# A change to a kernel

A Trainium2 kernel in Tile. Each change is traced through the code before it is run; then its result is given, and at the end why.

## The inputs

From the reference program:

~~~python
D_MODEL = 1024
BATCH = 1
SEQ = 256
DEPTH = 2
CTX_LEN = 256
GRID_W = 64
HEAD_DIM = 64
ATTN_WIDTH = D_MODEL // 2
SGU_WIDTH = D_MODEL // 4
FOURIER_WIDTH = D_MODEL // 4
MIX_WIDTH = ATTN_WIDTH + SGU_WIDTH + FOURIER_WIDTH
N_Q_HEADS = ATTN_WIDTH // HEAD_DIM
N_KV_HEADS = N_Q_HEADS // 4
KV_WIDTH = N_KV_HEADS * HEAD_DIM
SGU_HEAD_DIM = 64
N_SGU_HEADS = SGU_WIDTH // SGU_HEAD_DIM
FOURIER_GROUP_DIM = 64
N_FOURIER_GROUPS = FOURIER_WIDTH // FOURIER_GROUP_DIM
IN_WIDTH = ATTN_WIDTH + 2 * KV_WIDTH + 2 * SGU_WIDTH + FOURIER_WIDTH
Q_END = ATTN_WIDTH
K_END = Q_END + KV_WIDTH
V_END = K_END + KV_WIDTH
U_END = V_END + SGU_WIDTH
G_END = U_END + SGU_WIDTH
WINDOW = 128
BLOCK = 128
CHUNK = 128
D_FF = 4 * D_MODEL
ROPE_THETA = 10000.0
EPS = 1e-6
NEG_INF = -1e30
DEPTH_2 = 1
PLE_DIM = 256
LRU_WIDTH = D_MODEL
LRU_BLOCKS = 8
LRU_BLOCK = LRU_WIDTH // LRU_BLOCKS
CONV_WIDTH = 4
LRU_C = 8.0
LRU_A_MIN = 0.9
LRU_A_MAX = 0.999
GLA_HEADS = 4
GLA_RANK = 16
GLA_TAU = 16.0
def setup_inputs(seed=0):
    out = dict(first_inputs(seed))
    for name, value in second_inputs(seed + 1).items():
        if name != "x":
            out[name + "_2"] = value
    return out
def setup_inputs(seed=0):
    import zlib
    import numpy as np
    out = dict(_drawn_inputs(seed))
    spreads = {}
    factors = {'sink': 8.0,
     'b_sgu': 7.235,
     'g_sgu': 36.945,
     'ln2_g_2': 8.696,
     'ln2_b_2': 8.138,
     'w_ple_gate_2': 23.648,
     'b_ple_gate_2': 200.0,
     'p_2': 5.972,
     'w_ple_2': 5.931}
    for name, (base, spread) in spreads.items():
        noise = np.random.default_rng([zlib.crc32(name.encode()), seed]).standard_normal(out[name].shape)
        drawn = base * np.exp(spread * noise) if base else spread * noise
        out[name] = __import__('jax').numpy.asarray(drawn.astype(out[name].dtype))
    for name, factor in factors.items():
        out[name] = (out[name] * factor).astype(out[name].dtype)
    return out
~~~

## The kernel

This version passes the check below. Parts that the changes do not touch are left out, as marked.

~~~python
import math
from contextlib import ExitStack
import numpy as np
import concourse.bass as bass
import concourse.tile as tile
from concourse import mybir
from concourse._compat import with_exitstack
F32 = mybir.dt.float32
F32R = mybir.dt.float32r
U8 = mybir.dt.uint8
U32 = mybir.dt.uint32
I32 = mybir.dt.int32
# ... lines 13 to 16 left out
P = 128
D = 1024
S = 256
T = 512
KC = 8
NE = 32
# ... lines 23 to 100 left out
def layout(i):
# ... lines 102 to 106 left out
    A["w_ada0"] = np.ascontiguousarray(i["w_ada"][0, :, :2 * D].reshape(KC, P, 2, KC, P).transpose(3, 1, 0, 2, 4)).reshape(
# ... lines 108 to 138 left out
    w2 = i["w_in_2"][0]
    sp = np.cumsum([0, 1024, 1024, 512, 512, 1024, 1024, 16, 1024, 1024])
    seg = [w2[:, sp[n]:sp[n + 1]] for n in range(9)]
# ... lines 142 to 155 left out
    A["w_ple"] = np.ascontiguousarray(i["w_ple_2"][0].reshape(2, P, D).transpose(1, 0, 2))
# ... lines 157 to 161 left out
class Emit:
# ... lines 163 to 165 left out
    def run(self):
        with ExitStack() as top:
            tc = self.tc
            self.turn = 0
            self.w1 = self.ring(top, "w1", 4, "right")
            self.rings = [self.w1] * 4
            self.cst = top.enter_context(tc.tile_pool(name="cst", bufs=1, side="left"))
            with ExitStack() as sx:
                self.xp = sx.enter_context(tc.tile_pool(name="xp", bufs=1, side="left"))
                self.load_consts()
                with ExitStack() as s1:
                    self.tm = s1.enter_context(tc.tile_pool(name="tm1", bufs=2, side="left"))
                    self.c1 = s1.enter_context(tc.tile_pool(name="c1", bufs=1, side="left"))
                    self.yp = s1.enter_context(tc.tile_pool(name="yp", bufs=3, side="left"))
                    self.wh = s1.enter_context(tc.tile_pool(name="wh1", bufs=3, side="left"))
# ... lines 181 to 183 left out
                self.h1 = self.keep.tile([P, 2, D], F32, name="h1")
# ... lines 185 to 192 left out
                self.wh = s5.enter_context(tc.tile_pool(name="wh2", bufs=3, side="right"))
# ... lines 194 to 196 left out
            self.w2 = self.ring(top, "w2", 9, "left")
# ... lines 198 to 203 left out
            self.w3 = self.ring(top, "w3", 5, "left")
# ... lines 205 to 207 left out
            self.w4 = self.ring(top, "w4", 2, "left")
# ... lines 209 to 257 left out
    def begin(self):
        nc, A, tc = self.nc, self.A, self.tc
        with ExitStack() as s0:
# ... lines 261 to 281 left out
            def norm():
                pa = self.aux()
# ... lines 284 to 289 left out
                return self.rs(r, 1.0 / D, EPS)
            def mod(k):
# ... lines 292 to 294 left out
                nc.scalar.activation(ev[:, k % 2 * S:k % 2 * S + S], pm[:, 0:S], AF.Copy)
            def fin(k):
                e, pf = ev[:, k % 2 * S:k % 2 * S + S], self.aux()
# ... lines 298 to 308 left out
            def gemm(ms, ks):
                for k in ks:
                    for m in ms:
                        wh, wl = w[m]
                        self.mm(acc[m], wh[:, k, :], h[0][:, k, :], k == 0, False)
                        self.mm(acc[m], wh[:, k, :], h[1][:, k, :], False, False)
                        self.mm(acc[m], wl[:, k, :], h[0][:, k, :], False, k == KC - 1)
            with tc.manual_schedule():
# ... lines 317 to 324 left out
                nc.scalar.activation(R, pb, AF.Copy)
# ... lines 326 to 349 left out
                nc.scalar.activation(self.kT, acc[0], AF.Copy)
                gemm((1,), (KC - 1,))
                nc.vector.tensor_copy(vT, acc[1])
                for m in range(4):
                    gemm((2 + m,), (KC - 1,))
                    nc.scalar.activation(self.qT[:, m, :], acc[2 + m], AF.Copy)
                    if m == 0:
                        self.turned(self.kT[:, 256:512], self.aux())
# ... lines 358 to 374 left out
    def values(self, vT, pt):
        for t in range(4):
            self.tr(pt[:, t * P:t * P + P], vT[:, t * P:t * P + P])
        self.nc.vector.tensor_copy(self.vt.rearrange("p a b -> p (a b)"), pt)
# ... lines 379 to 382 left out
    def mm(self, out, lhsT, rhs, start=True, stop=True):
        self.nc.tensor.matmul(out, lhsT, rhs, start=start, stop=stop)
# ... lines 385 to 392 left out
    def aux(self):
        return self.bank("aux", 1 if self.ps.name == "ps0" else 3)
    def gbank(self):
        return self.pg.tile([P, 512], F32, tag="g", name="g")
    def slot(self, pool=None):
        if pool is None:
            pool = self.rings[self.turn % len(self.rings)]
            self.turn += 1
        return pool.tile([P, 2048], F32, tag="raw", name="raw")
    def load(self, src, pool=None, late=False):
        raw = self.slot(pool)
# ... lines 404 to 412 left out
    def halves(self, raw, cut, pools=None):
        k, n = raw.shape[1:]
        out = []
        for j in range(2):
# ... lines 417 to 421 left out
            self.nc.scalar.activation(hi, r, AF.Copy)
# ... lines 423 to 425 left out
    def split(self, f, hi, lo):
        self.nc.scalar.activation(hi, f, AF.Copy)
        self.nc.gpsimd.tensor_sub(lo, f, hi.bitcast(F32))
    def gemm_t(self, out, w, m, h, c0, c1, ks=range(KC), first=True, last=True):
        (wh, wl), (hh, hl) = w, h
        ks = list(ks)
        for i, k in enumerate(ks):
            a, b = wh[:, i, m * P:m * P + P], wl[:, i, m * P:m * P + P]
            self.mm(out, a, hh[:, k, c0:c1], first and i == 0, False)
            self.mm(out, a, hl[:, k, c0:c1], False, False)
            self.mm(out, b, hh[:, k, c0:c1], False, last and i == len(ks) - 1)
    def gemm_2(self, outs, w, h, c0, c1):
        for k in range(KC):
            for p, (wh, wl) in zip(outs, w):
                self.mm(p, wh[:, k, :], h[0][:, k, c0:c1], k == 0, False)
                self.mm(p, wh[:, k, :], h[1][:, k, c0:c1], False, False)
                self.mm(p, wl[:, k, :], h[0][:, k, c0:c1], False, k == KC - 1)
    def gemm_r(self, out, w, h, t0):
        hh, hl = h
        nk = w[0][0].shape[1]
        for j in range(2):
            wh, wl = w[j]
            for i in range(nk):
# ... lines 449 to 451 left out
                self.mm(out, a, wl[:, i, :], False, False)
# ... lines 453 to 459 left out
    def cols(self, sums, n=S):
        nt = n // P
        pa = self.aux()
# ... lines 463 to 475 left out
    def spread(self, r, pb=None):
        if pb is None:
            pb = self.aux()
# ... lines 479 to 517 left out
    def feed(self, sums, l, n, st, k, y, src, more=True):
# ... lines 519 to 526 left out
        nc.scalar.activation(y[:, k, :], src, AF.Copy, scale=gg)
# ... lines 528 to 533 left out
    def chain(self, st, y, sums, h=None, nxt=None):
# ... lines 535 to 538 left out
        ra = self.rs(c[:, 0, :], 1.0 / D, EPS)
        pb = self.spread(ra, self.aux())
        if nxt:
# ... lines 542 to 547 left out
            pc = self.spread(self.rs(v, 1.0 / D, EPS), self.aux())
# ... lines 549 to 567 left out
    def ada(self, l, *gs):
        nc = self.nc
        for g in gs:
            ps = self.bank("ada", 1)
            for k in range(KC):
# ... lines 573 to 576 left out
                if k < KC - 1:
                    yield
            ev = self.tm.tile([P, T], F32, tag="ev", name="adev", bufs=1)
            nc.scalar.activation(ev, ps, AF.Copy)
            pt = self.aux()
            for b in range(4):
                self.tr(pt[:, b * P:b * P + P], ev[:, b * P:b * P + P])
            src = pt.rearrange("p (b j r) -> p j b r", b=4, j=4)[:, :, :, 0:2]
# ... lines 585 to 590 left out
            yield
    def tick(self, n=1):
        for _ in range(n):
            next(self.todo, None)
# ... lines 595 to 600 left out
    def mixers(self, l, mx, h, m, order):
# ... lines 602 to 612 left out
        def kv():
            w = self.weight(A["w_in"][l, 0], 1)
            vT = self.tm.tile([P, T], F32, tag="ev", name="vT", bufs=1)
            for c0, c1, _ in (XS, CS):
                p = [self.bank()[:, :S] for j in range(2)]
                self.gemm_2(p, w, h, c0, c1)
                nc.scalar.activation(kT[:, c0:c1], p[0], AF.Copy)
                nc.scalar.activation(vT[:, c0:c1], p[1], AF.Copy)
            self.turned(kT[:, 256:512], self.aux())
            self.values(vT, self.aux())
        def q():
            for c in range(2):
# ... lines 625 to 629 left out
                for j in range(2):
# ... lines 631 to 635 left out
                    nc.scalar.activation(qT[:, 2 * c + j, c0:T], p, AF.Copy)
                    self.turned(qT[:, 2 * c + j, 256:512], self.aux())
# ... lines 638 to 655 left out
        def dft():
            s = self.slot()
# ... lines 658 to 694 left out
    def attend(self, mx, t, qT, kT, vt, sk, am, m):
# ... lines 696 to 700 left out
        for g in range(4):
# ... lines 702 to 728 left out
            for kv in range(2):
                pp = self.aux()
# ... lines 731 to 734 left out
                if kv == 0:
                    nc.scalar.activation(dst, src, AF.Copy)
# ... lines 737 to 740 left out
            po = self.aux()[:, 0:256]
# ... lines 742 to 745 left out
            nc.scalar.activation(mT[:, g - 1:g + 1, (t % 2) * P:(t % 2) * P + P],
                                 po.rearrange("p (g q) -> p g q", g=2), AF.Copy)
# ... lines 748 to 771 left out
    def fourier(self, st, ft, dft_s, dft_c, mT):
        nc = self.nc
        for c in range(2):
# ... lines 775 to 778 left out
            nc.scalar.activation(a, p, AF.Copy)
# ... lines 780 to 783 left out
    def merge(self, l, mT, st, h, a, b):
        nc = self.nc
        gm = self.pr("g_mix", 8, l)
        c0, c1, _ = st
# ... lines 788 to 795 left out
    def ff(self, l, streams):
# ... lines 797 to 800 left out
        with tc.tile_pool(name="ffp%d" % l, bufs=2, side="left") as fp:
# ... lines 802 to 829 left out
            def down(g, sts, last=False):
# ... lines 831 to 833 left out
                for c in range(2):
# ... lines 835 to 837 left out
                    for i in range(4):
                        p = self.bank()[:, :c1 - c0]
                        self.gemm_t(p, w[i // 2], i % 2, a, c0, c1, ks=range(4))
                        for st in sts:
# ... lines 842 to 844 left out
                            if g == 0:
                                nc.scalar.activation(o, q, AF.Copy)
                            else:
                                nc.vector.tensor_add(o, o, q)
                            if last:
# ... lines 850 to 873 left out
    def block2(self):
# ... lines 875 to 880 left out
        def b4(name, bufs=1):
# ... lines 882 to 888 left out
        proj(lambda m, p: nc.scalar.activation(q[:, m, :], p, AF.Copy, scale=128.0 ** -0.5), 2)
        pg = self.aux()
# ... lines 891 to 893 left out
        nc.scalar.activation(gl, pg[:16, :S], AF.Copy)
        for t in range(2):
            for c in range(2):
                p = self.aux()
                for b in range(4):
                    self.tr(p[:, b * P:b * P + P], x[:, 4 * c + b, t * P:t * P + P])
                nc.scalar.activation(self.h1[:, t, 512 * c:512 * c + 512], p, AF.Copy)
        xc = self.xp.tile([P, KC, S], F32, tag="x", name="xc")
        ya = self.ya = self.late.tile([P, KC, S], F32, name="ya")
        proj(lambda m, p: nc.scalar.activation(k_[:, m, :], p, AF.Copy), 2)
# ... lines 904 to 906 left out
        for hd in range(4):
            pz = self.gbank()[:, :S]
# ... lines 909 to 920 left out
        def conv(m, p):
            xp = bp.tile([P, S + 4], F32, tag="xp", name="xp", bufs=2)
            nc.gpsimd.memset(xp[:, 0:4], 0.0)
            nc.scalar.activation(xp[:, 4:], p, AF.Copy)
# ... lines 925 to 931 left out
        v = bp.tile([P, 2, D], F32, tag="b8", name="v", bufs=2)
        for c in range(4):
            w = self.weight(A["w_in2"][self.n2], 0)
            self.n2 += 1
            for t in range(2):
                p = self.bank()[:, :256]
                self.gemm_r(p, w, h, t * P)
                nc.scalar.activation(v[:, t, 256 * c:256 * c + 256], p, AF.Copy)
# ... lines 940 to 982 left out
    def ahead(self):
        w1, w2, w3, w4 = (lambda: self.w1), (lambda: self.w2), (lambda: self.w3), (lambda: self.w4)
        pools = iter([w2] * 9 + [w1] * 4 + [w3] * 5 + [w4] * 2 + [w2] * 4)
        self.W = {0: ([], []), 1: ([], [])}
        for _ in range(7):
            yield
        for e in range(2):
            for k in range(KC):
                self.W[e][0].append(self.up_chunk(NE - 1 - e, k, next(pools)()))
                yield
            for c in range(4):
                self.W[e][1].append(self.dn_chunk(NE - 1 - e, c, next(pools)()))
                yield
    def hsplit(self, name):
        return tuple(self.late.tile([P, KC, S], F32R, tag="H", name=name + e, bufs=2) for e in ("hi", "lo"))
    def block2_out(self):
# ... lines 999 to 1001 left out
        for nh in range(2):
            pt = [self.bank(), self.bank()]
            for kh in range(2):
# ... lines 1005 to 1007 left out
                for t in range(2):
                    for j in range(2):
                        for i in range(2):
                            k = 4 * kh + 2 * j + i
                            a, b = yh[:, k, t * P:t * P + P], yl[:, k, t * P:t * P + P]
                            self.mm(pt[t], a, w[j][0][:, i, :], k == 0, False)
                            self.mm(pt[t], a, w[j][1][:, i, :], False, False)
                            self.mm(pt[t], b, w[j][0][:, i, :], False, k == KC - 1)
            for t in range(2):
                d = xt[:, t, 512 * nh:512 * nh + 512]
                nc.vector.scalar_tensor_tensor(d, d, ALPHA, pt[t], op0=ALU.mult, op1=ALU.add)
    def block2_end(self):
# ... lines 1020 to 1022 left out
        next(route)
        self.pu = self.start(lambda q: self.ident[:, NE * q + NE - 1:NE * q + NE])
        g, be = self.pr("ln1_g"), self.pr("ln1_b")
        for t in range(2):
            self.norm_tok(xt[:, t, :], xt[:, t, :])
            for c in range(2):
                p = self.bank() if t else self.aux()
# ... lines 1030 to 1038 left out
        for _ in range(3):
            next(route)
# ... lines 1041 to 1051 left out
    def gla(self, b4, q, k, b64, b128, v):
# ... lines 1053 to 1063 left out
        for t in range(2):
            p = self.aux()
# ... lines 1066 to 1068 left out
        QK = [(b4("K", 4), b4("K", 4)) for _ in range(2)]
        for n, L in enumerate((128,) + LEVELS):
# ... lines 1071 to 1092 left out
            if L == 128:
                p = self.aux()
                scores(p, K, Q, 0, 1)
                nc.scalar.activation(S1.rearrange("p h i -> p (h i)"), p, AF.Copy)
                continue
            for t in range(2):
                p = self.aux()
# ... lines 1100 to 1104 left out
        for hd in range(4):
            p = self.gbank()
# ... lines 1107 to 1111 left out
            nc.scalar.activation(o[:, 2 * hd:2 * hd + 2, :].rearrange("p a b -> p (a b)"), p, AF.Copy)
# ... lines 1113 to 1124 left out
    def lru(self, b4, lw, xc, ya):
        nc, sp = self.nc, self.sp
        br, bi = self.pr("lru_b_r"), self.pr("lru_b_i")
        for half in range(2):
            r, i, a, th = b4("Q", 2), b4("K", 4), b4("Q", 2), b4("K", 4)
            for m in range(4):
                g = 4 * half + m
                p = self.gbank()
# ... lines 1133 to 1149 left out
    def decay(self):
# ... lines 1151 to 1153 left out
        e, w, w2, s, mn = (z[:, 8 * i:8 * i + 8] for i in range(5))
# ... lines 1155 to 1159 left out
        nc.vector.tensor_mul(w2, w, w)
        nc.vector.tensor_scalar(s, w2, 1.0 / 19, 1.0 / 17, op0=ALU.mult, op1=ALU.add)
        for m in (15, 13, 11, 9, 7, 5, 3, 1):
            nc.vector.tensor_mul(s, s, w2)
# ... lines 1164 to 1167 left out
    def router(self, bp, hT):
# ... lines 1169 to 1181 left out
        yield
        for t in range(2):
            pl = self.aux()[:, 0:NE]
# ... lines 1185 to 1193 left out
            yield
        pr = self.aux()
# ... lines 1196 to 1204 left out
        pc = self.aux()
# ... lines 1206 to 1208 left out
        yield
    def gates(self, mp, pt):
# ... lines 1211 to 1219 left out
        for t in range(2):
            self.tr(pt[:NE, t * P:t * P + P], G[:, t, :])
        nc.vector.tensor_copy(self.GT, pt[:NE, 0:S])
# ... lines 1223 to 1227 left out
        at, n, c8, val = z[:, 320:352], z[:, 352:384], z[:, 384:392], z[:, 392:402].rearrange("p (a b) -> p a b", b=5)
# ... lines 1229 to 1262 left out
    def start(self, sel):
        pu = [self.gbank() for g in range(2)]
# ... lines 1265 to 1268 left out
    def moe(self, st):
# ... lines 1270 to 1276 left out
        w1, w2, w3, w4 = self.w1, self.w2, self.w3, self.w4
        self.rings, self.turn = [w2] * 5 + [w1] * 4 + [w3] * 5 + [w4] * 2 + [w2] * 4, 0
        def aux():
            return ps.tile([P, 512], F32, tag="aux", name="aux", bufs=2)
# ... lines 1281 to 1285 left out
        def row(i, h):
            p = aux()
# ... lines 1288 to 1291 left out
        def gather(rk, n, out):
# ... lines 1293 to 1300 left out
            for k in range(0, KC, 2):
                p = aux()
# ... lines 1303 to 1309 left out
                yield
        def gathered(rk, n):
            out = []
            for _ in gather(rk, n, out):
                pass
            return out[0]
        def block(sets, W, sel, first=False, last=False, out=None, mid=None):
            up, dn = W
            gTs, aTs = [], []
            for rk, G, xg, o in sets:
                pu = sel if type(sel) is list else self.start(sel)
                for k in range(KC):
                    wk = up(k)
                    for g in range(2):
                        for h in range(2):
                            self.mm(pu[g][64 * h:64 * h + C, :], xg[:, k, o:o + C],
                                    wk[:, g * D + h * 512:g * D + h * 512 + 512], False, k == KC - 1)
                go = mp.tile([P, 2, 2, 64], F32, tag="go", name="go", bufs=1)
                pg = aux()
# ... lines 1329 to 1335 left out
                nc.scalar.activation(gT, pg[:, 0:S], AF.Copy)
# ... lines 1337 to 1347 left out
                nc.scalar.activation(sg, gc, AF.Sigmoid, scale=1.702)
                nc.vector.scalar_tensor_tensor(uc, uc, 1.0, gc, op0=ALU.add, op1=ALU.mult)
                nc.vector.tensor_mul(uc, uc, sg)
                if mid:
                    mid()
                p = aux()
                for c in range(4):
                    self.tr(p[:, c * P:c * P + P], uc[:, c * P:c * P + P])
                aT = mp.tile([P, 4, 2, 64], F32, tag=("aT", "gc")[len(aTs)], name="aT", bufs=1)
                nc.scalar.activation(aT.rearrange("p c h s -> p (c h s)"), p, AF.Copy)
                aTs.append(aT)
            pds = [aux() for _ in sets]
            for k in range(KC):
                wk = dn(k // 2) if k % 2 == 0 else wk
                for aT, pd in zip(aTs, pds):
                    for h in range(2):
                        self.mm(pd[64 * h:64 * h + 64, :], aT[:, k % 4, k // 4, :],
                                wk[:, (k % 2) * D + 512 * h:(k % 2) * D + 512 * h + 512], k == 0, k == KC - 1)
            for gT, pd in zip(gTs, pds):
                y = mp.tile([P, 512], F32, tag="sg", name="y", bufs=1)
                nc.vector.tensor_copy(y, pd)
                for t in range(2):
                    po = acc[t]
                    if out is not None:
                        po = [self.gbank() for h in range(2)]
                    for h in range(2):
                        self.mm(po[h], gT[64 * h:64 * h + 64, t * P:t * P + P], y[64 * h:64 * h + 64, :], first, last)
                        if out is not None:
                            d = out[:, t, 512 * h:512 * h + 512]
                            nc.vector.tensor_add(d, d, po[h])
        wg = {}
        def gates(h):
            for k in range(2):
                wg[k, h] = self.load(A["w_gate"][k, h], w1, True)
        def ahead(e):
            ev = nc.values_load(self.pi[0:1, e:e + 1], engines=[mybir.EngineType.SP], min_val=0, max_val=NE - 1)
            if e == NE - 1:
                n = len(self.rings)
                self.rings = [self.rings[(self.turn + i) % n] for i in range(n)]
                self.rings, self.turn = [r for r in self.rings if r is not w1], 0
            up = [self.up_chunk(ev, k) for k in range(KC)]
            dn = [self.dn_chunk(ev, c) for c in range(4)]
            if e == NE - 1:
                gates(0)
            W[e] = up.__getitem__, dn.__getitem__
        def rest(num_items):
            num = mc.tile([P, 4], F32, name="num")
            ctr, ei, exi, off = (num[:, i:i + 1] for i in range(4))
            w, b = mc.tile([P, NE], F32, name="wsel"), mc.tile([P, NE], F32, name="bsel")
            rg = mc.tile([P, 2, 2], F32, name="rg")
            sel = mc.tile([P, 4], F32, name="sel")
            idx = mc.tile([1, 1], I32, name="idx")
            nc.vector.memset(ctr, 0.0)
            exm = mc.tile([P, NE], F32, name="exm")
            nc.vector.tensor_copy(exm, self.ex)
            nc.vector.tensor_scalar(exm[:, BIG:BIG + 1], exm[:, BIG:BIG + 1], -1.0, None, op0=ALU.add)
            def pick(out, src):
                nc.vector.tensor_mul(b, src, w)
                nc.vector.tensor_reduce(out, b, axis=AX.X, op=ALU.add)
            def item():
                nc.vector.tensor_scalar(b, self.ex, ctr, None, op0=ALU.is_gt)
                nc.vector.scalar_tensor_tensor(w, self.cum, ctr, b, op0=ALU.is_gt, op1=ALU.subtract)
                pick(ei, self.perm)
                nc.vector.tensor_copy(idx, ei[0:1, :])
                pick(exi, exm)
                nc.vector.tensor_sub(off, ctr, exi)
                nc.vector.tensor_scalar(off, off, 1.0, float(C), op0=ALU.add, op1=ALU.mult)
                for t in range(2):
                    pick(rg[:, 0, t:t + 1], self.rk[:, t, :])
                    pick(rg[:, 1, t:t + 1], self.G[:, t, :])
                nc.vector.tensor_scalar(rg[:, 0, :], rg[:, 0, :], off, None, op0=ALU.subtract)
                for q in range(4):
                    nc.vector.tensor_scalar(sel[:, q:q + 1], ei, float(NE * q), io[:, S:S + 1], op0=ALU.add,
                                            op1=ALU.is_equal)
            item()
            with tc.For_i(0, num_items, 1):
                ev = nc.values_load(idx[0:1, 0:1], engines=[mybir.EngineType.SP], min_val=0, max_val=NE - 1)
                rk = rg[:, 0, :, None]
                block([(rk, rg[:, 1, :, None], gathered(rk, 1), 0)], (lambda k: self.up_chunk(ev, k, w2), lambda c: self.dn_chunk(ev, c, w2)),
                      lambda q: sel[:, q:q + 1], True, True, x2)
# ... lines 1428 to 1441 stand in the diff
                for i in range(2):
                    p = row(i, h)
                    for t in range(2):
                        if i == 0:
                            nc.vector.scalar_tensor_tensor(x2[:, t, s], self.h1[:, t, s], ALPHA, p, op0=ALU.mult, op1=ALU.mult)
                        else:
                            nc.vector.scalar_tensor_tensor(x2[:, t, s], p, ALPHA, x2[:, t, s], op0=ALU.mult, op1=ALU.add)
# ... lines 1449 to 1465 stand in the diff
                self.mm(p[64 * h:64 * h + 64, :], self.oh0[:, t, :], self.h1[:, t, 512 * h:512 * h + 512], t == 0, t == 1)
        r = mp.tile([P, 512], F32, tag="sg", name="r", bufs=1)
        nc.scalar.activation(r[:, 0:256], p[:, 0:256], AF.Copy)
        nc.vector.tensor_copy(r[:, 256:512], p[:, 256:512])
        p = aux()
        for c in range(4):
            self.tr(p[:, c * P:c * P + P], r[:, c * P:c * P + P])
        xg = mp.tile([P, KC, 256], F32, tag="xg", name="xg")[:, :, :C]
        for k in range(KC):
            i = P * (k % 4) + 64 * (k // 4)
            a = slice(k, k + 1)
            if k % 2:
                nc.vector.tensor_scalar(xg[:, k, :], p[:, i:i + C], g1[:, a], b1[:, a], op0=ALU.mult, op1=ALU.add)
            else:
                nc.scalar.activation(xg[:, k, :], p[:, i:i + C], AF.Identity, scale=g1[:, a], bias=b1[:, a])
        self.gates(mp, aux())
        self.order(mp)
        sp = mc.tile([P, 4, NE], F32, name="sp")
        for q in range(4):
            nc.vector.tensor_scalar(sp[:, q, :], self.perm, float(NE * q), io[:, S:S + 1], op0=ALU.add, op1=ALU.is_equal)
        rb = mc.tile([P, 2, 1], F32, name="rb")
        nc.vector.tensor_scalar(rb, self.rk[:, :, BIG:BIG + 1], -float(C), None, op0=ALU.add)
        nx, e0 = [], 0
        for e in range(NE):
            sets = [(self.rk[:, :, e:e + 1], self.G[:, :, e:e + 1], xg, (e - e0) * C)]
            if e == BIG:
                sets.append((rb, sets[0][1], xb, 0))
            if e == 0:
                more = gather(self.rk[:, :, 1:4], 3, nx)
            elif e % 4 == 1 and e + 3 < NE:
                more = gather(self.rk[:, :, e + 3:e + 7], 4, nx)
            steps = 4 if e == 0 else (0, 2, 1, 1)[e % 4]
# ... lines 1498 to 1503 stand in the diff
                nx = []
            if e == 0:
                self.tick(4)
            elif e < NE - 1:
                ahead(e + 1)
            if e == BIG - 1:
                xb = gathered(rb, 1)
            if e == TAIL:
                last = tail()
                next(last)
            elif e == TAIL + 1:
                rw, pw, x2 = next(last)
# ... lines 1516 to 1521 stand in the diff
            for h in range(2):
                s = slice(512 * h, 512 * h + 512)
                nc.vector.tensor_add(n[:, s], n[:, s], acc[t][h])
            self.norm_tok(n, n)
        def turn(t):
            n = x2[:, t, :]
            for c in range(2):
                p = aux() if t else self.gbank()
                for b in range(4):
                    self.tr(p[:, b * P:b * P + P], n[:, (4 * c + b) * P:(4 * c + b) * P + P])
                for b in range(4):
                    k = 4 * c + b
                    nc.scalar.activation(hT[t][:, k, :], p[:, b * P:b * P + P], AF.Identity,
                                         scale=self.pr("ln2_g")[:, k:k + 1], bias=self.pr("ln2_b")[:, k:k + 1])
            nc.gpsimd.tensor_mul(n, n, rw[0])
            nc.gpsimd.tensor_add(n, n, rw[1])
        def gate(t, h, a, b):
            p = pa.tile([P, 512], F32, name="acc%d%d" % (t, h if a == 0 else 0))[:, 0:b - a]
            for k in range(KC):
                i = (k % 4) * 512
                self.mm(p, hT[t][:, k, :], wg[k // 4, h][:, i + a:i + b], k == 0, k == KC - 1)
            s = slice(512 * h + a, 512 * h + b)
            z = mp.tile([P, 512], F32, tag=("sg", "uc", "gc")[h if a == 0 else 2], name="z", bufs=1)[:, 0:b - a]
            nc.vector.tensor_add(z, p, rw[2][:, s])
            nc.scalar.activation(z, z, AF.Sigmoid)
            nc.vector.tensor_mul(z, z, pw[:, t, s])
            nc.vector.tensor_add(z, z, x2[:, t, s])
            nc.sync.dma_start(self.out[t * P:t * P + P, s], z)
        turn(0)
        gate(0, 0, 0, 512)
        turn(1)
        gate(0, 1, 0, 512)
        gate(1, 0, 0, 512)
        gate(1, 1, 0, 256)
        gate(1, 1, 256, 512)
def kernel(**inputs):
    import concourse.bacc as _bacc
    from concourse.bass_utils import run_bass_kernel_spmd as _run
    arrays = layout({k: np.asarray(v) for k, v in inputs.items()})
    nc = _bacc.Bacc("TRN2", target_bir_lowering=False, num_devices=1)
    A = {n: nc.dram_tensor(n, a.shape, mybir.dt.from_np(a.dtype), kind="ExternalInput").ap() for n, a in arrays.items()}
    out = nc.dram_tensor("out", (S, D), F32, kind="ExternalOutput").ap()
    with tile.TileContext(nc) as tc:
        Emit(tc, A, out).run()
    r = _run(nc, [arrays], core_ids=[0])
    return r.results[0]["out"].reshape(1, S, D)
~~~

## The check

Each version is built for the chip and then run in the instruction-level simulator with its race detector on. The run must end, and the outputs must be finite and agree with the reference within bounds. A version can fail by a data race, a semaphore race, a deadlock, NaN or inf, wrong values, a read of memory that it has not written, or a refusal by the build. The simulator fills memory that was never written with NaN and refuses most reads of bytes that still belong to an earlier tile. Tile gives a tile its slot at its first write; tiles of one tag take their slots in the order in which the code first writes them, while other ready work may be reordered; a deadlock over slots is found when the kernel is built. The race detector takes semaphore waits and drains, with what follows from them, as order. Queue order serves between TensorE's matmuls and transposes, except in the row-tile case below; on another engine it does not order a compute instruction's write after an earlier compute instruction's read, whatever the distance. It also counts as data races, when nothing orders them, two engines on one PSUM bank and 32-partition quadrant, reads included; two matmuls from different row tiles of one tiling mode into one bank and quadrant; and two Pool instructions in which different Q7 cores both read or both write the same 16 partitions, the cores being counted from each operand's start partition. A wait on an engine's compute instruction covers its earlier compute instructions. Most reads of SBUF or PSUM bytes last written under another tensor's name are refused, padding included.

## Change 1, to the kernel above

~~~diff
--- before.py
+++ after.py
@@ -1428,14 +1428,14 @@
                 nc.vector.tensor_scalar(ctr, ctr, 1.0, None, op0=ALU.add)
                 item()
         def tail():
-            wl, pt = self.slot(), self.slot()[:, 0:2 * S].rearrange("p (k s) -> p k s", k=2)
+            wl, pt = self.slot(w3), self.slot(w4)[:, 0:2 * S].rearrange("p (k s) -> p k s", k=2)
             nc.sync.dma_start(wl, A["w_ple"].rearrange("p a b -> p (a b)"))
             nc.sync.dma_start(pt, A["p_t"])
             r0, r1, pw = (self.slot(w3) for _ in range(3))
             x2 = self.slot(w4).rearrange("p (t d) -> p t d", t=2)
             nc.sync.dma_start(r1[:NE, 0:D], A["b_down"])
             pw = pw.rearrange("p (t d) -> p t d", t=2)
-            self.rings = [w2] * 9 + [w1] * 4 + [w3] * 2 + [w4]
+            self.rings = [w2] * 9 + [w1] * 4 + [w3]
             yield
             for h in range(2):
                 s = slice(512 * h, 512 * h + 512)
@@ -1449,17 +1449,18 @@
             for t in range(2):
                 for h in range(2):
                     self.mm(acc[t][h], self.GT[:, t * P:t * P + P], r1[:NE, 512 * h:512 * h + 512], False, False)
-            for t in range(2):
-                for h in range(2):
-                    p = aux()
-                    for k in range(2):
-                        self.mm(p, pt[:, k, t * P:t * P + P], wl[:, k * D + 512 * h:k * D + 512 * h + 512], k == 0, k == 1)
-                    nc.scalar.activation(pw[:, t, 512 * h:512 * h + 512], p, AF.Copy)
             rw = (r0[:, 0:D], r0[:, D:2 * D], r1[:, D:2 * D])
             for i in range(3):
                 for h in range(2):
                     nc.scalar.activation(rw[i][:, 512 * h:512 * h + 512], row(2 + i, h), AF.Copy)
             yield rw, pw, x2
+            for t in range(2):
+                for h in range(2):
+                    p = aux() if t + h == 0 else self.gbank()
+                    for k in range(2):
+                        self.mm(p, pt[:, k, t * P:t * P + P], wl[:, k * D + 512 * h:k * D + 512 * h + 512], k == 0, k == 1)
+                    nc.scalar.activation(pw[:, t, 512 * h:512 * h + 512], p, AF.Copy)
+                    yield
         p = aux()
         for t in range(2):
             for h in range(2):
@@ -1498,6 +1499,8 @@
             def mid():
                 for _ in range(steps):
                     next(more, None)
+                if e == NE - 1:
+                    next(last)
             block(sets, W.pop(e), (lambda q: sp[:, q, e:e + 1]) if e else self.pu, e == 0, e == NE - 1, mid=mid)
             if e == 0 or e % 4 == 3 and e + 1 < NE:
                 xg, e0 = nx[0], e + 1
@@ -1516,6 +1519,8 @@
                 num = nc.values_load(self.cnt[0:1, 0:1], min_val=0, max_val=4 * S // (C + 1))
         rest(num)
         gates(1)
+        for _ in last:
+            pass
         hT = [mp.tile([P, KC, 256], F32, tag="xg", name="h2T")[:, :, 0:P] for t in range(2)]
         for t in range(2):
             n = x2[:, t, :]
~~~

### Trace

1. The diff, in order.
 - `tail` opening: `wl` moves from the rotating ring to `w3`, `pt` to `w4`; tag "raw", [P, 2048] F32, 8 KiB per partition each.
 - `self.rings` shrinks from 16 entries to 14.
 - The four `w_ple` products move behind `yield rw, pw, x2` and become four resumable steps; PSUM is `aux()` for the first and `gbank()` for the others.
 - `mid` at e = 31 calls `next(last)`.
 - After `gates(1)`, `for _ in last` drains the rest.

2. Slot counts. `w3` has 5 slots, `w4` 2. Long-lived in `w3`: `wl`, `r0`, `r1`, `pw`; in `w4`: `pt`, `x2`. That leaves one `w3` slot and no `w4` slot, which the ring `[w2] * 9 + [w1] * 4 + [w3]` matches. `self.slot(w3)` does not advance `turn`. No pool grows, so SBUF space is unchanged.

3. Can taking slots in the middle of the stream deadlock? Chunks take 12 ring entries per expert, from `turn = 0` at `ahead(2)`, in a cycle of 20: w3 at 9-13, w4 at 14-15. Expert starts run 0, 12, 4, 16, 8 and repeat. `TAIL` is in omitted lines. For TAIL = 4 mod 5, expert TAIL+1 starts at 16 and takes 16-19 and 0-7: no w3, no w4. Everything held there belongs to expert TAIL, whose block is issued before `next(last)` at TAIL+1. So `wl`, `r1`, `pt`, then `x2` and `r0`, get slots from an earlier block. For another phase, `r1` or `x2` could wait on chunks of TAIL+1, but the old code also took `r0`, `r1` and `x2` from these pools. The remaining risk depends on the unseen constant.

4. `pw` is now first written at e = 31. Before that `w3` holds `wl`, `r1`, `r0`, leaving two slots for chunks until then. With 14 entries and 12 chunks per expert, an expert takes at most one w3 chunk.

5. At `ahead(31)` the w1 entries are filtered out: 10 entries remain for 12 chunks, so w3 can occur twice, ten chunks apart: up0 with dn2, or up1 with dn3. Does the ACT copy to `pw` then wait for a dn chunk, which needs the later `aT`? The five claims are `wl`, `r1`, `r0`, one up chunk, one dn chunk; `pw` waits for the up chunk. All eight up chunks are read by `wk = up(k)` matmuls before `mid()` runs, so its release does not need `aT`. With one w3 chunk, `pw` simply takes the fifth slot.

6. w2 sees 10 or 11 claims on 9 slots for expert 31. The tenth waits for the oldest w2 up chunk of the same expert, consumed before any dn chunk. SP behind it holds `gates(0)` and later loads, none of which the up matmuls need. `gates(0)` takes two w1 slots and `gates(1)` two more: four of four.

7. Generator steps: call 1 at TAIL stops at the bare `yield`; call 2 returns `rw, pw, x2`; call 3 in `mid` emits t=0, h=0 and yields. If BIG were 31, `mid` would run twice and emit two steps; four exist, so no StopIteration. The final loop emits the rest and ends. `last` inside `mid` is the variable of `moe`, since `mid` is not nested in `block`.

8. PSUM. Step one takes `aux` between `pg` and the transpose `p`; its reader is the immediate `activation` into `pw`, then the bank frees. At this point `pg` has been copied to `gT`. Later steps use tag "g" after the loop; the loop's `po` tiles are done. Each has its own start and stop (`k == 0, k == 1`), so no accumulation crosses a bank. `acc` is untouched.

9. Data. `wl` and `pt` are DMA-written at TAIL under the same tiles, and read later, two reads across the `For_i`; they keep their slots because readers remain. The loop uses only `w2` for weights. `pw` is written in four quarters covering [2, 1024], all before `gate` reads `pw[:, t, s]`. Operands are the same shapes as before: lhsT [128, 128], rhs [128, 512], PSUM to SBUF on ScalarE.

10. The moved bias matmul and `rw` copies keep their order: `r1[:NE, 0:D]` is still read from `b_down`, `r1[:, D:2*D]` is a disjoint half. Tile supplies the waits for all new accesses.

11. Weighing: the riskiest access is the late first write of `pw`, closed by the up matmuls preceding `mid()`. A slot deadlock around TAIL is the remaining doubt. The forecast is a pass.

Verdict before the run: it passes the check (chance of passing: 75 in 100).

### Result

The version passed the check.

## Why change 1 passed

A near version deadlocked:

~~~text
DeadlockException: Deadlock detected!
Tile raw_16639 (needed by I-16579, BassTileLoopBlock from kernel.py::1423) is waiting for a slot of tag 'raw' (without tag= or offset=, a tile's tag is its name) of pool 'w2' (bufs=9); only 1 of that tag's slots is held (by raw_15381), but this control-flow block can't start until as many are free as its body uses.
Tile raw_16774 (needed by I-16775, InstDMACopy from kernel.py::407) is waiting for a slot of tag 'raw' (without tag= or offset=, a tile's tag is its name) of pool 'w1' (bufs=4); all of that tag's slots are held by raw_15382, raw_16455, raw_16457, raw_16772.
[cut]
~~~

From that version to this one:

~~~diff
--- before.py
+++ after.py
@@ -1429,5 +1429,5 @@
                 item()
         def tail():
-            wl, pt = self.slot(), self.slot()[:, 0:2 * S].rearrange("p (k s) -> p k s", k=2)
+            wl, pt = self.slot(w3), self.slot(w4)[:, 0:2 * S].rearrange("p (k s) -> p k s", k=2)
             nc.sync.dma_start(wl, A["w_ple"].rearrange("p a b -> p (a b)"))
             nc.sync.dma_start(pt, A["p_t"])
@@ -1436,5 +1436,5 @@
             nc.sync.dma_start(r1[:NE, 0:D], A["b_down"])
             pw = pw.rearrange("p (t d) -> p t d", t=2)
-            self.rings = [w2] * 9 + [w1] * 4 + [w3] * 2 + [w4]
+            self.rings = [w2] * 9 + [w1] * 4 + [w3]
             yield
             for h in range(2):
~~~

The weak point is how long `wl` and `pt` now live. Their reads moved behind `yield rw, pw, x2`: one product step runs in `mid` at the last expert, and three run in `for _ in last`, after `rest(num)` and `gates(1)`. A slot they occupy is therefore held across `with tc.For_i(0, num_items, 1)`.

The loop body takes its chunks from `w2`, and `gates` takes four slots of `w1`, which has four. The line that keeps this right is `wl, pt = self.slot(w3), self.slot(w4)[...]`.

The near version used `self.slot()` twice. Its message names `raw_15381`, likely `wl`, as the one held slot of `w2`. The loop block cannot start until as many slots are free as its body uses, while the last readers of `wl` stand after the loop. It also names `raw_15382`, likely `pt`, among the four holders of `w1`, so a further `w1` load, likely from `gates(1)`, waits while the remaining `pt` reads follow it. The loop-entry rule comes from the message.

In `w3` the long-lived tiles are `wl`, `r0`, `r1` and `pw`, four of five; in `w4`, `pt` and `x2`, two of two. The ring `[w2] * 9 + [w1] * 4 + [w3]` asks later chunks for exactly what is left.

On a chip. No chip run of this version is shown, and a pass in the simulator leaves that open.

The trace in hindsight. Steps 2 and 6 carry the verdict: the slot totals of `w3` and `w4`, and `w1` "four of four". Step 9 notes that the loop uses only `w2`, but no step says that the loop needs its `w2` slots free at entry, which is what the move to `w3` secures.

Step 9 is false in "two reads across the For_i": three of the four product steps come after the loop, six matmuls, each reading both `wl` and `pt`. Step 10 is false in calling the bias matmul and the `rw` copies moved: the diff leaves those lines as they were, and only the `w_ple` products move, to behind them.

Step 3 rested on `TAIL`, which is left out. Its chosen phase is doubtful: consecutive tiles in `w2` then `w1` likely put the turn at 4, which fits TAIL = 2 mod 5, where expert TAIL+1 does take two `w3` and two `w4` slots. The pass settles that this builds.

To carry over. When a tile's reads move past a dynamic loop, check which pool its slot comes from: the loop's pool must have as many slots free at entry as the body uses, and a later load that needs a slot that the tile keeps waits for those reads.
